# A change to a kernel

A Trainium2 kernel in raw Bass. Each change is traced through the code before it is run; then its result is given, and at the end why.

## The inputs

From the reference program:

~~~python
D_MODEL = 1024
BATCH = 1
SEQ = 512
DEPTH = 1
MIX_WIDTH = D_MODEL
MOBA_HEADS = 4
MOBA_WIDTH = MIX_WIDTH // 4
MOBA_DH = MOBA_WIDTH // MOBA_HEADS
MOBA_BLOCK = 256
MOBA_TOPK = 3
MOBA_Q_CHUNK = 16
MLSTM_HEADS = 4
MLSTM_WIDTH = MIX_WIDTH // 2
MLSTM_DV = MLSTM_WIDTH // MLSTM_HEADS
MLSTM_DQK = MLSTM_DV // 2
MLSTM_CHUNK = 64
MLSTM_CONV = 4
NSA_HEADS = 4
NSA_WIDTH = MIX_WIDTH - MOBA_WIDTH - MLSTM_WIDTH
NSA_DH = NSA_WIDTH // NSA_HEADS
NSA_CMP_LEN = 32
NSA_CMP_STRIDE = 16
NSA_CMP_HIDDEN = 256
NSA_SEL_BLOCK = 64
NSA_TOPN = 8
NSA_WINDOW = 512
NSA_Q_CHUNK = 64
D_FF = 4 * D_MODEL
NORM_EPS = 1e-6
NEG_INF = -1e30
IN_SPLITS = (
    MOBA_WIDTH, MOBA_WIDTH, MOBA_WIDTH,
    MLSTM_HEADS * MLSTM_DQK, MLSTM_HEADS * MLSTM_DQK,
    MLSTM_WIDTH, MLSTM_WIDTH,
    MLSTM_HEADS, MLSTM_HEADS,
    NSA_WIDTH,
    NSA_DH, NSA_DH, NSA_DH, NSA_DH, NSA_DH, NSA_DH,
    3 * NSA_HEADS,
)
D_IN = sum(IN_SPLITS)
kernel_name = 'hybrid_moba_mlstm_nsa_trunk'
def setup_inputs(seed: int = 0) -> dict:
    key = jax.random.key(seed)
    ks = jax.random.split(key, 14)
    f32 = jnp.float32
    def normal(k, shape, scale):
        return jax.random.normal(k, shape, f32) * scale
    qk_width = 2 * MLSTM_HEADS * MLSTM_DQK
    i_bias = normal(ks[5], (DEPTH, MLSTM_HEADS), 0.1)
    f_bias = jnp.linspace(3.0, 6.0, MLSTM_HEADS, dtype=f32)[None, :] + normal(ks[6], (DEPTH, MLSTM_HEADS), 0.1)
    return {
        'x': normal(ks[0], (BATCH, SEQ, D_MODEL), 1.0),
        'norm_g': 1.0 + normal(ks[1], (DEPTH, 4, D_MODEL), 0.02),
        'w_in': normal(ks[2], (DEPTH, D_MODEL, D_IN), D_MODEL ** -0.5),
        'mlstm_conv_w': normal(ks[3], (DEPTH, MLSTM_CONV, qk_width), MLSTM_CONV ** -0.5),
        'mlstm_conv_b': normal(ks[4], (DEPTH, qk_width), 0.02),
        'mlstm_gate_b': jnp.stack([i_bias, f_bias], axis=1),
        'nsa_cmp_pe': normal(ks[7], (DEPTH, 2, NSA_CMP_LEN, NSA_DH), 0.02),
        'nsa_cmp_w1': normal(ks[8], (DEPTH, 2, NSA_CMP_LEN * NSA_DH, NSA_CMP_HIDDEN), (NSA_CMP_LEN * NSA_DH) ** -0.5),
        'nsa_cmp_w2': normal(ks[9], (DEPTH, 2, NSA_CMP_HIDDEN, NSA_DH), NSA_CMP_HIDDEN ** -0.5),
        'head_g': 1.0 + normal(ks[10], (DEPTH, MIX_WIDTH), 0.02),
        'w_out': normal(ks[11], (DEPTH, MIX_WIDTH, D_MODEL), MIX_WIDTH ** -0.5),
        'w_mlp1': normal(ks[12], (DEPTH, D_MODEL, D_FF), D_MODEL ** -0.5),
        'w_mlp2': normal(ks[13], (DEPTH, D_FF, D_MODEL), D_FF ** -0.5),
    }
def setup_inputs(seed=0):
    import zlib
    import numpy as np
    out = dict(_drawn_inputs(seed))
    spreads = {}
    factors = {'mlstm_conv_b': 7.032, 'nsa_cmp_pe': 5.116, 'head_g': 3.844}
    for name, (base, spread) in spreads.items():
        noise = np.random.default_rng([zlib.crc32(name.encode()), seed]).standard_normal(out[name].shape)
        drawn = base * np.exp(spread * noise) if base else spread * noise
        out[name] = jnp.asarray(drawn.astype(out[name].dtype))
    for name, factor in factors.items():
        out[name] = (out[name] * factor).astype(out[name].dtype)
    return out
~~~

## The kernel

This version passes the check below. Parts that the changes do not touch are left out, as marked.

~~~python
from contextlib import ExitStack
import concourse.bass as bass
from concourse import mybir
ALU = mybir.AluOpType
ACT = mybir.ActivationFunctionType
AX = mybir.AxisListType
F32 = mybir.dt.float32
F32R = mybir.dt.float32r
BF16 = mybir.dt.bfloat16
I32 = mybir.dt.int32
P = 128
SEQ = 512
D = 1024
NT = SEQ // P
NC = D // P
DH = 64
DV = 128
HEADS = 4
FF = 4 * D
EPS = 1e-6
NEG = -1e30
CMP_STRIDE, CMP_LEN, CMP_HID = 16, 32, 256
NCMP = (SEQ - CMP_LEN) // CMP_STRIDE + 1
NP_ = NCMP + 1
MQ, MK, MV, LQ, LK, LV, LO, LI, LF, NQ, KC, VC, KSL, VSL, KWN, VWN, NG, DIN = (
    0, 256, 512, 768, 1024, 1280, 1792, 2304, 2308, 2312, 2568, 2632, 2696, 2760, 2824, 2888, 2952, 2964)
BV, BS, BW, BG, BI, BF, BN = 0, 256, 320, 384, 396, 400, 404
CHUNK = 2048
RAW = 2
C_B, C_LQ, C_LK, C_LO, C_KVS, C_NQ, C_LV, C_MQ, C_MK, C_CMP, C_WO, C_MLP = 0, 2, 3, 4, 6, 7, 8, 10, 11, 12, 16, 20
FB = 8
NB = FF // P // FB
PER_BLOCK = FB // 2 + FB // 2
NCHUNK = C_MLP + NB * PER_BLOCK
J_B, J_CONV, J_LO, J_LI, J_LF, J_KV, J_KS, J_NQ, J_GC, J_LV, J_MQ, J_MK, J_MB, J_H = (
# ... lines 36 to 44 left out
WO_BANK = [0, 6, 2, 4]
YT_BANK = [4, 5, 2, 3, 4, 5, 2, 3]
SETS = [(0, 1, 6, 7), (2, 3, 4, 5)]
# ... lines 48 to 51 left out
def build(nc, x, norm_g, w_in, conv_w, conv_b, gate_b, cmp_pe, cmp_w1, cmp_w2, head_g, w_out, w1, w2, out):
    ctx = ExitStack()
    with ctx:
        base = (nc.sbuf_base + 63) // 64 * 64
        cursor = [base]
        def at(name, shape, dt, offset):
            return nc.alloc_sbuf_tensor_at(name, shape, dt, offset=offset)
        def put(name, shape, dt):
            size = 2 if dt == BF16 else 4
            for d in shape[1:]:
                size *= d
            size = (size + 63) // 64 * 64
            cursor[0] += size
            return at(name, shape, dt, cursor[0] - size)
        raw = [put(f"raw{r}", [P, CHUNK], F32) for r in range(RAW)]
        ring_h = [put(f"ring_h{r}", [P, CHUNK], F32R) for r in range(3)]
        ring_l = [put(f"ring_l{r}", [P, CHUNK], F32R) for r in range(3)]
        o_xt = cursor[0]
        xT_h = put("xT_h", [P, NC, SEQ], F32R)
        xT_l = put("xT_l", [P, NC, SEQ], F32R)
        W = at("W", [P, HEADS, NT, NT, P], F32, o_xt)
        pT = at("pT", [P, 2, 2, NT, SEQ], F32, o_xt)
        xres = put("xres", [P, NT, D], F32)
        gain_a = put("gain_a", [P, D], F32)
        ident = put("ident", [P, P], F32)
# ... lines 77 to 80 left out
        rows = put("rows", [28, P], F32)
        cols = put("cols", [P, 28], F32)
        pe_rows = put("pe_rows", [CMP_LEN, P], F32)
        gb = put("gb", [HEADS, 2], F32)
        w2k = put("w2k", [P, 2, 2, DH], F32)
        w2v = put("w2v", [P, 2, DH], F32)
        peT = put("peT", [P, CMP_LEN], F32)
# ... lines 88 to 93 stand in the diff
        emc = put("emc", [P, NT, HEADS], F32)
        kcT = put("kcT", [P, NP_], F32)
        gel = put("gel", [P, 2, 2 * NP_], F32)
        gelr = put("gelr", [P, 2, HEADS, NP_], F32)
# ... lines 98 to 107 left out
        o_m = o_a + 32896
# ... lines 109 to 129 left out
        cexp = at("cexp", [P, NT, 4, NP_], F32, o_r)
        cexpT = at("cexpT", [P, NT, P], F32, o_r + 2048)
        vbd = at("vbd", [P, HEADS * DH], F32, o_r + 4096)
        hT_h = at("hT_h", [P, FB, SEQ], F32R, o_m)
        hT_l = at("hT_l", [P, FB, SEQ], F32R, o_m + 16384)
# ... lines 135 to 145 stand in the diff
            return ctx.enter_context(nc.semaphore(name))
        x_in = [sem(f"x_in{t}") for t in range(NT)]
        small_in = sem("small_in")
        gain0_in = sem("gain0_in")
        gain1_in, gain2_in, gain3_in = sem("gain1_in"), sem("gain2_in"), sem("gain3_in")
        raw_in = [sem(f"raw_in{r}") for r in range(RAW)]
        dup_in = sem("dup_in")
        stored = sem("stored")
        consts = sem("consts")
        hi_done, lo_done = sem("hi_done"), sem("lo_done")
# ... lines 156 to 161 stand in the diff
        read_v, read_a = sem("read_v"), sem("read_a")
        chain = sem("chain")
        conv_lin, conv_acc, conv_sig = sem("conv_lin"), sem("conv_acc"), sem("conv_sig")
# ... lines 165 to 182 left out
        yt_done, yh_ready, yl_ready = sem("yt_done"), sem("yh_ready"), sem("yl_ready")
        wo_done, o_sq, x1_ready, x1_sq, hm_ready = (sem(n) for n in ("wo_done", "o_sq", "x1_ready", "x1_sq", "hm_ready"))
        hmt_done, hmh_ready, hml_ready = sem("hmt_done"), sem("hmh_ready"), sem("hml_ready")
# ... lines 186 to 191 stand in the diff
            inside = [C_B, C_LO, C_LV, C_CMP, C_CMP + 1, C_CMP + 2, C_WO, C_WO + 1]
            if c in inside:
                return part_used, inside.index(c) + 1
            if c < C_WO:
                return job_done, {C_B + 1: J_B + 4, C_LQ: J_CONV + 2, C_LK: J_CONV + 4, C_LO + 1: J_LO + 4,
# ... lines 197 to 203 left out
            half, q = divmod(k - FB // 2, 2)
# ... lines 205 to 207 left out
        def chunk_parts(c):
# ... lines 209 to 226 left out
            if c < C_MLP:
                kset, half = divmod(c - C_WO, 2)
# ... lines 229 to 236 left out
            half, q = divmod(k - FB // 2, 2)
# ... lines 238 to 240 left out
        def size(c):
            n = chunk_parts(c)[0]
            return n * (4 if n > 256 else 8)
        def grid(t, c):
            n = chunk_parts(c)[0]
            return t[:, 0:size(c)].rearrange("p (k n) -> p k n", n=n)
        block = ctx.enter_context(nc.Block())
        @block.sync
        def _(sp):
# ... lines 250 to 255 stand in the diff
                for j, ((n0, n), src) in enumerate(parts):
                    if C_CMP <= c < C_WO:
                        dst = view[DH * j:DH * j + DH, :, :]
                    elif C_WO <= c < C_MLP:
                        kk = src.shape[1]
                        dst = view[:, k0:k0 + kk, :]
                        k0 += kk
# ... lines 263 to 273 stand in the diff
                if c == C_MLP:
                    sp.wait_ge(s_done, 2 * NT * N_NSA)
                    sp.dma_start(gain_b[:], norm_g[0, 2:3, :].to_broadcast([P, D])).then_inc(gain2_in, 16)
                if c == C_MLP + PER_BLOCK:
                    sp.wait_ge(x1_ready, NT)
# ... lines 279 to 301 stand in the diff
                                    pattern=[[-1, P]], channel_multiplier=1).then_inc(consts, 1)
            nc.gpsimd.affine_select(out=mask_c[:], in_=mask_c[:], compare_op=ALU.is_ge, fill=NEG,
                                    base=1 - CMP_LEN, pattern=[[P, NT], [0, 2], [-CMP_STRIDE, NP_]],
                                    channel_multiplier=1).then_inc(consts, 1)
            nc.gpsimd.affine_select(out=vis[:], in_=vis[:], compare_op=ALU.is_ge, fill=0.0,
                                    base=1 - CMP_LEN, pattern=[[P, NT], [-CMP_STRIDE, NP_]],
                                    channel_multiplier=1).then_inc(consts, 1)
            nc.gpsimd.affine_select(out=sel[:], in_=sel[:], compare_op=ALU.not_equal, fill=1.0, base=0,
                                    pattern=[[-1, HEADS], [0, P]], channel_multiplier=1).then_inc(consts, 1)
# ... lines 311 to 317 stand in the diff
            for h in range(HEADS):
                pool.wait_ge(w_exp, h + 1)
                for i in range(NT):
                    last = nc.gpsimd.affine_select(out=W[:, h, i, i, :], in_=W[:, h, i, i, :], compare_op=ALU.is_ge,
                                                   fill=0.0, base=0, pattern=[[1, P]], channel_multiplier=-1)
# ... lines 323 to 327 left out
            nc.gpsimd.tensor_tensor(hid[:], hid[:], rn, ALU.mult).then_inc(ml_y, 1)
            pool.wait_ge(ml_y, 1)
            yml = y[:, :, 256:768].rearrange("p t (h d) -> p t h d", h=HEADS)
            nc.gpsimd.tensor_tensor(yml, yml, hid[:], ALU.mult).then_inc(ml_y, 1)
            low_half(C_WO + 2)
            low_half(C_WO + 3)
            pool.wait_ge(nsa_rn, 1)
            rn = stat[:, R_NSA:R_NSA + 16].rearrange("p (t h o) -> p t h o", h=HEADS, o=1).to_broadcast([P, NT, HEADS, DH])
            yn = y[:, :, 768:1024].rearrange("p t (h d) -> p t h d", h=HEADS)
# ... lines 337 to 355 stand in the diff
                    act.wait_ge(ml_o, len(ML_UNITS))
                elif c >= 3:
# ... lines 358 to 378 stand in the diff
                if n == 0:
                    act.wait_ge(params_ready, 1)
                nc.scalar.activation(qkT[:, n, :], ps[:, (J_CONV + n) % 8, :], ACT.Identity,
                                     scale=cols[:, 12 + n:13 + n], bias=cols[:, 16 + n:17 + n]).then_inc(conv_lin, 1)
# ... lines 383 to 393 left out
            act.wait_ge(read_v, J_B + NT)
            nc.scalar.activation(gt[:], zB[:, :, BG:BG + 12], ACT.Sigmoid).then_inc(gates_ready, 1)
            for t in range(NT):
                act.wait_ge(job_done, J_LO + t + 1)
                nc.scalar.activation(y[:, t, 256:768], ps[:, (J_LO + t) % 8, :], ACT.Sigmoid).then_inc(read_a, 1)
# ... lines 399 to 401 left out
            act.wait_ge(job_done, J_LF + 1)
            nc.scalar.activation(g_row[:, 0, :], ps[0:HEADS, J_LF % 8, :], ACT.Abs, bias=gb[:, 1:2]).then_inc(lf_step, 1)
            act.wait_ge(lf_step, 1)
            nc.scalar.activation(g_row[:, 0, :], g_row[:, 0, :], ACT.Exp, scale=-1.0).then_inc(lf_step, 1)
            act.wait_ge(lf_step, 2)
            nc.scalar.activation(g_row[:, 0, :], g_row[:, 0, :], ACT.Ln, bias=1.0).then_inc(lf_ready, 1)
            act.wait_ge(job_done, J_KV + 1)
            for j in range(2):
                for a in range(2):
                    src = ps[DH * j:DH * j + DH, J_KV % 8, :].rearrange("p (n b) -> p b n", b=16)[:, :, a:a + NCMP]
# ... lines 412 to 517 left out
            def y_high(k):
                c = K_ORDER[k]
                act.wait_ge(yt_done, k + 1)
                nc.scalar.activation(xT_h[:, c, :], ps[:, YT_BANK[k], :], ACT.Copy,
                                     scale=cols[:, 20 + c:21 + c]).then_inc(yh_ready, 1)
# ... lines 523 to 538 left out
            def hm_high(t):
                act.wait_ge(hmt_done, t + 1)
                for b in range(2):
                    nc.scalar.activation(xT_h[:, 4 * b:4 * b + 4, t * P:(t + 1) * P],
                                         ps[:, WO_BANK[t] + b, :].rearrange("p (c q) -> p c q", c=4),
                                         ACT.Copy).then_inc(hmh_ready, 1)
            for t in range(NT):
                act.wait_ge(wo_done, 2 * t + 2)
                if t:
# ... lines 548 to 556 stand in the diff
            hm_high(NT - 2)
            hm_high(NT - 1)
            high_half(C_MLP + 1)
            high_half(C_MLP + 2)
            c = C_MLP + 3
            for b in range(NB):
                for f in range(FB):
                    n = FB * b + f
# ... lines 565 to 567 left out
                    nc.scalar.activation(relu[:, n % 2, :], ps[:, SETS[b % 2][f % 4], :], ACT.Relu).then_inc(relu_ready, 1)
                    act.wait_ge(relu_ready, n + 1)
                    nc.scalar.activation(hT_h[:, f, :], relu[:, n % 2, :], ACT.Square).then_inc(hh_ready, 1)
                    if f % 2 == 1 and c < NCHUNK:
                        high_half(c)
                        c += 1
                for q in range(FB // 2):
# ... lines 575 to 589 stand in the diff
            def link(ins):
                steps[0] += 1
                ins.then_inc(chain, 1)
                dve.wait_ge(chain, steps[0])
            def rsqrt(ss, r, n, width):
                v, a, yv = stat[:, WK:WK + n], stat[:, WK + 8:WK + 8 + n], stat[:, r:r + n]
                if n > 8:
                    v, a = wide[:, 0:n], wide[:, 16:16 + n]
                link(nc.vector.tensor_scalar(v, stat[:, ss:ss + n], 1.0 / width, EPS, ALU.mult, ALU.add))
                link(nc.vector.tensor_scalar(yv.bitcast(I32), v.bitcast(I32), -0.5, float(0x5f3759df), ALU.mult, ALU.add))
                link(nc.vector.tensor_scalar(v, v, -0.5, None, ALU.mult))
                for k in range(3):
                    if n == 1:
                        link(nc.vector.scalar_tensor_tensor(a, yv, v, yv, ALU.mult, ALU.mult))
                    else:
                        link(nc.vector.tensor_tensor(a, yv, yv, ALU.mult))
                        link(nc.vector.tensor_tensor(a, a, v, ALU.mult))
# ... lines 607 to 629 stand in the diff
            dve.wait_ge(params_t, 1)
            nc.vector.tensor_copy(cols[:], ps[:, PARAM_BANK, 0:28]).then_inc(params_ready, 1)
            nc.vector.tensor_copy(peT[:], ps[:, PARAM_BANK, 64:96]).then_inc(params_ready, 1)
            def silu(n):
                dve.wait_ge(conv_sig, n + 1)
                nc.vector.scalar_tensor_tensor(qkT[:, n, :], qkT[:, n, :], 1.0 if n < 2 else DH ** -0.5,
                                               sig[:, n % 2, :], ALU.mult, ALU.mult).then_inc(silu_done, 1)
            for n in range(4):
# ... lines 638 to 647 left out
                nc.vector.tensor_copy(stat[:, WK:WK + 1], stat[:, WK:WK + 1]).then_inc(conv_acc, 1)
# ... lines 649 to 656 left out
            dve.wait_ge(job_done, J_LI + 1)
            nc.vector.scalar_tensor_tensor(g_row[:, 1, :], ps[0:HEADS, J_LI % 8, :], gb[:, 0:1], g_row[:, 0, :],
                                           ALU.add, ALU.subtract).then_inc(read_v, 1)
# ... lines 660 to 832 left out
            for u in range(NU):
# ... lines 834 to 845 left out
                if u == 2:
                    dve.wait_ge(ml_ss, 16)
                    rsqrt(SS_ML, R_ML, 16, DV).then_inc(ml_rn, 1)
                    dve.wait_ge(ml_rn, 1)
                if g == N_NSA and i == 3:
                    dve.wait_ge(y_ss, 2)
                    rsqrt(SS_NSA, R_NSA, 16, DH).then_inc(nsa_rn, 1)
# ... lines 853 to 862 left out
            nc.vector.tensor_tensor(ym, ym, stat[:, R_MB:R_MB + 16].rearrange("p (t h o) -> p t h o", h=HEADS, o=1)
                                    .to_broadcast([P, NT, HEADS, DH]), ALU.mult).then_inc(moba_y, 1)
            for k in range(2, 8):
                y_low(k)
            def hm_low(t):
                for b in range(2):
                    dve.wait_ge(hmh_ready, 2 * t + b + 1)
                    nc.vector.tensor_tensor(xT_l[:, 4 * b:4 * b + 4, t * P:(t + 1) * P],
                                            ps[:, WO_BANK[t] + b, :].rearrange("p (c q) -> p c q", c=4),
                                            xT_h[:, 4 * b:4 * b + 4, t * P:(t + 1) * P].bitcast(F32),
# ... lines 873 to 895 stand in the diff
                    dve.wait_ge(relu_ready, n + 1)
                    nc.vector.tensor_tensor(sq[:, n % 2, :], relu[:, n % 2, :], relu[:, n % 2, :], ALU.mult).then_inc(sq_ready, 1)
                    dve.wait_ge(sq_ready, n + 1)
                    dve.wait_ge(hh_ready, n + 1)
                    nc.vector.tensor_tensor(hT_l[:, f, :], sq[:, n % 2, :], hT_h[:, f, :].bitcast(F32),
                                            ALU.subtract).then_inc(hl_ready, 1)
                for half in range(2):
                    banks = SETS[(b + 1 + half) % 2]
                    for t in range(NT):
                        n = 8 * b + 4 * half + t
                        dve.wait_ge(down_done, n + 1)
                        ya = y[:, t, 512 * half:512 * half + 512]
                        if b == 0:
                            nc.vector.tensor_copy(ya, ps[:, banks[t], :]).then_inc(acc_ready, 1)
# ... lines 910 to 924 stand in the diff
                nc.tensor.matmul(o, sh, mh, start=start, stop=False)
                nc.tensor.matmul(o, sh, ml, start=False, stop=False)
                return nc.tensor.matmul(o, sl, mh, start=False, stop=stop)
            def bank_free(n):
                if n >= 8:
                    pe.wait_ge(*reads(n - 8))
            def chunk(c):
# ... lines 932 to 952 stand in the diff
                                       wh[:, k, :], wl[:, k, :], kk == 0, kk == NC - 1)
                        if q == 1:
                            last.then_inc(job_done, 1)
                        elif t == NT - 1:
                            last.then_inc(part_used, 1)
            def feature_group(j0, c):
                wh, wl = chunk(c)
                for j in range(2):
                    bank_free(j0 + j)
                    if j0 + j == PARAM_BANK:
                        pe.wait_ge(params_ready, 2)
                    for k in range(NC):
# ... lines 965 to 977 stand in the diff
                for t in range(NT):
                    last = nc.tensor.transpose(ps[0:HEADS, job % 8, t * P:(t + 1) * P], zB[:, t, b0:b0 + HEADS], ident[:])
                last.then_inc(job_done, 1)
            feature_group(J_KV, C_KVS)
            feature_group(J_NQ, C_NQ)
            bank_free(J_GC)
            pe.wait_ge(read_v, reads(J_LF)[1])
            for k, r in enumerate((1, 0)):
                for t in range(NT):
# ... lines 987 to 993 stand in the diff
                bank_free(J_MB + h)
                nc.tensor.matmul(ps[:, (J_MB + h) % 8, :], sel[:, h, :], g_row[:, 2, :], start=True, stop=True).then_inc(job_done, 1)
            bank_free(J_H)
            for q in range(4):
                wh, wl = chunk(C_CMP + q)
# ... lines 999 to 1002 left out
                last.then_inc(job_done if q == 3 else part_used, 1)
# ... lines 1004 to 1008 left out
            last.then_inc(job_done, 1)
# ... lines 1010 to 1148 left out
            def hm_transposes(t):
                pe.wait_ge(hm_ready, t + 1)
                for c in range(NC):
                    last = nc.tensor.transpose(ps[:, WO_BANK[t] + c // 4, (c % 4) * P:(c % 4) * P + P],
                                               ow[:, t % 2, c * P:(c + 1) * P], ident[:])
                last.then_inc(hmt_done, 1)
# ... lines 1155 to 1176 left out
                pe.wait_ge(yl_ready, k + 1)
                project(0, 0, k, k + 1)
                project(0, 1, k, k + 1)
            for t in range(1, NT):
                project(t, 0, 0, NC)
                project(t, 1, 0, NC)
                if t >= 2:
                    hm_transposes(t - 2)
            hm_transposes(NT - 2)
            hm_transposes(NT - 1)
            pe.wait_ge(hml_ready, 2 * NT)
            for b in range(NB):
                c0 = C_MLP + PER_BLOCK * b
                for f in range(FB):
                    n = FB * b + f
                    wh, wl = chunk(c0 + f // 2)
                    if f >= 4:
                        pe.wait_ge(relu_ready, n - 3)
                    elif b >= 1:
                        pe.wait_ge(acc_ready, 8 * (b - 1) + f + 1)
                    for k in range(NC):
# ... lines 1198 to 1205 stand in the diff
                            if q == 0 and half == 0 and b >= 1:
                                pe.wait_ge(acc_ready, 8 * (b - 1) + 4 + t + 1)
                            if q == 0 and half == 1:
                                pe.wait_ge(relu_ready, FB * b + FB)
                            for k in range(4):
                                f = 4 * q + k
                                if t == 0 and half == 0:
                                    pe.wait_ge(hl_ready, FB * b + f + 1)
                                last = mm3(ps[:, banks[t], :], hT_h[:, f, t * P:(t + 1) * P], hT_l[:, f, t * P:(t + 1) * P],
                                           wh[:, k, :], wl[:, k, :], f == 0, f == FB - 1)
                            if q == 1:
                                last.then_inc(down_done, 1)
                            elif t == NT - 1:
                                last.then_inc(part_used, 1)
# ... lines 1220 to 1235 left out
~~~

## The check

Each version is built for the chip and then run in the instruction-level simulator with its race detector on. The run must end, and the outputs must be finite and agree with the reference within bounds. A version can fail by a data race, a semaphore race, a deadlock, NaN or inf, wrong values, a read of memory that it has not written, or a refusal by the build. The simulator fills memory that was never written with NaN and refuses most reads of bytes that still belong to an earlier tile.

## Change 1, to the kernel above

~~~diff
--- before.py
+++ after.py
@@ -88,6 +88,7 @@
         junkb = put("junkb", [P, DV], F32)
         wide = put("wide", [P, 48], F32)
         zero1 = put("zero1", [P, 1], F32)
+        eps1 = put("eps1", [P, 1], F32)
         stat = put("stat", [P, 256], F32)
         gt = put("gt", [P, NT, 12], F32)
         gcol = put("gcol", [P, NT, HEADS], F32)
@@ -135,11 +136,12 @@
         ow = at("ow", [P, 2, D], F32, o_m + 32768)
         relu = at("relu", [P, 2, SEQ], F32, o_m + 40960)
         sq = at("sq", [P, 2, SEQ], F32, o_m + 45056)
+        yg = at("yg", [P, NT, D // 2], F32, o_m + 32768)
         assert o_r + 6144 <= nc.sbuf_usable_end and o_m + 49152 <= nc.sbuf_usable_end, (o_r + 6144, nc.sbuf_usable_end)
         ps = ctx.enter_context(nc.psum_tensor("ps", [P, 8, 512], F32))
         SS_X, SS_ML, SS_NSA, SS_MB, SS_O, SS_X1, SS_Y = 0, 4, 20, 36, 52, 56, 60
         R_X, R_ML, R_NSA, R_MB, R_O, R_X1, R_Y = 68, 72, 88, 104, 120, 124, 128
-        NMAX, RSUM, WK = 132, 180, 228
+        NMAX, RSUM, WK, ROOT = 132, 180, 228, 244
         def rsum(u, m):
             return RSUM + 2 * u + m
         def sem(name):
@@ -156,6 +158,8 @@
         part_used = sem("part_used")
         x_sq, hn_ready, xt_done, xh_ready, xl_ready = (sem(n) for n in
                                                       ("x_sq", "hn_ready", "xt_done", "xh_ready", "xl_ready"))
+        lo_first = sem("lo_first")
+        eps_set, root_done = sem("eps_set"), sem("root_done")
         params_t = sem("params_t")
         params_ready = sem("params_ready")
         job_done = sem("job_done")
@@ -186,6 +190,7 @@
         up_done, relu_ready, sq_ready, hh_ready, hl_ready = (sem(n) for n in (
             "up_done", "relu_ready", "sq_ready", "hh_ready", "hl_ready"))
         down_done, acc_ready, y_sq, res_ready = sem("down_done"), sem("acc_ready"), sem("y_sq"), sem("res_ready")
+        yg_ready, ss0_ready = sem("yg_ready"), sem("ss0_ready")
         def reads(n):
             return (read_v if READER[n] == "v" else read_a), READER[:n + 1].count(READER[n])
         def released(c):
@@ -250,6 +255,8 @@
             def load_chunk(c):
                 if c >= RAW:
                     sp.wait_ge(lo_done, c - RAW + 1)
+                    if c < RAW + 2:
+                        sp.wait_ge(lo_first, c - RAW + 1)
                 view = grid(raw[c % RAW], c)
                 parts = chunk_parts(c)[1]
                 k0 = 0
@@ -263,11 +270,26 @@
                     else:
                         dst = view[:, :, n0:n0 + n]
                     sp.dma_start(dst, src).then_inc(raw_in[c % RAW], 16)
-            for t in range(NT):
+            def load_x(t):
                 sp.dma_start(xres[:, t, :], x[0, t * P:(t + 1) * P, :]).then_inc(x_in[t], 16)
-                if t == 1:
-                    load_chunk(0)
-            for c in range(1, NCHUNK):
+            load_x(0)
+            sp.dma_start(gain_a[:], norm_g[0, 0:1, :].to_broadcast([P, D])).then_inc(gain0_in, 16)
+            load_chunk(0)
+            load_x(1)
+            load_chunk(1)
+            load_x(2)
+            load_x(3)
+            sp.dma_start(rows[0:16, :], conv_w[0].rearrange("k (c p) -> (k c) p", p=P)).then_inc(small_in, 16)
+            sp.dma_start(rows[16:20, :], conv_b[0].rearrange("(c p) -> c p", p=P)).then_inc(small_in, 16)
+            sp.dma_start(rows[20:28, :], head_g[0].rearrange("(c p) -> c p", p=P)).then_inc(small_in, 16)
+            sp.dma_start(pe_rows[:].rearrange("l (j d) -> l j d", j=2), cmp_pe[0].rearrange("j l d -> l j d")).then_inc(small_in, 16)
+            with nc.allow_non_contiguous_dma(reason="eight gate biases"):
+                sp.dma_start(gb[:], gate_b[0].rearrange("j h -> h j")).then_inc(small_in, 16)
+            load_chunk(2)
+            for s in range(2):
+                sp.dma_start(w2k[:, :, s, :], cmp_w2[0, 0].rearrange("(t p) d -> p t d", p=P)).then_inc(small_in, 16)
+            sp.dma_start(w2v[:], cmp_w2[0, 1].rearrange("(t p) d -> p t d", p=P)).then_inc(small_in, 16)
+            for c in range(3, NCHUNK):
                 if c == C_WO:
                     sp.wait_ge(hn_ready, NT)
                     sp.dma_start(gain_a[:], norm_g[0, 1:2, :].to_broadcast([P, D])).then_inc(gain1_in, 16)
@@ -279,23 +301,26 @@
                     sp.dma_start(gain_a[:], norm_g[0, 3:4, :].to_broadcast([P, D])).then_inc(gain3_in, 16)
                 load_chunk(c)
             for t in range(NT):
-                sp.wait_ge(res_ready, t + 1)
-                sp.dma_start(out[0, t * P:(t + 1) * P, :], xres[:, t, :]).then_inc(stored, 16)
-            sp.wait_ge(stored, 16 * NT)
+                for k, half in enumerate((1, 0)):
+                    sp.wait_ge(res_ready, 2 * t + k + 1)
+                    h0 = 512 * half
+                    sp.dma_start(out[0, t * P:(t + 1) * P, h0:h0 + 512], xres[:, t, h0:h0 + 512]).then_inc(stored, 16)
+            sp.wait_ge(stored, 16 * 2 * NT)
         def raw_full(c):
             return 16 * sum(len(chunk_parts(k)[1]) for k in range(c % RAW, c + 1, RAW))
         @block.gpsimd
         def _(pool):
             nc.gpsimd.memset(ident[:], 0.0).then_inc(consts, 1)
+            pool.wait_ge(consts, 1)
+            nc.gpsimd.affine_select(out=ident[:], in_=ident[:], compare_op=ALU.not_equal, fill=1.0, base=0,
+                                    pattern=[[-1, P]], channel_multiplier=1).then_inc(consts, 1)
             nc.gpsimd.memset(identb[:], 0.0).then_inc(consts, 1)
             nc.gpsimd.memset(mask_s[:], 0.0).then_inc(consts, 1)
             nc.gpsimd.memset(mask_c[:], 0.0).then_inc(consts, 1)
             nc.gpsimd.memset(vis[:], 1.0).then_inc(consts, 1)
             nc.gpsimd.memset(sel[:], 0.0).then_inc(consts, 1)
             nc.gpsimd.memset(zero1[:], 0.0).then_inc(consts, 1)
-            pool.wait_ge(consts, 7)
-            nc.gpsimd.affine_select(out=ident[:], in_=ident[:], compare_op=ALU.not_equal, fill=1.0, base=0,
-                                    pattern=[[-1, P]], channel_multiplier=1).then_inc(consts, 1)
+            pool.wait_ge(consts, 8)
             nc.gpsimd.affine_select(out=identb[:], in_=identb[:], compare_op=ALU.not_equal, fill=1.0, base=0,
                                     pattern=[[-1, P]], channel_multiplier=1).then_inc(consts, 1)
             nc.gpsimd.affine_select(out=mask_s[:], in_=mask_s[:], compare_op=ALU.is_ge, fill=NEG, base=0,
@@ -311,7 +336,8 @@
             def low_half(c):
                 pool.wait_ge(hi_done, c + 1)
                 n, r = size(c), ring_slot(c)
-                nc.gpsimd.tensor_tensor(ring_l[r][:, 0:n], raw[c % RAW][:, 0:n], ring_h[r][:, 0:n].bitcast(F32),
+                n0 = n // 2 if c < 2 else 0
+                nc.gpsimd.tensor_tensor(ring_l[r][:, n0:n], raw[c % RAW][:, n0:n], ring_h[r][:, n0:n].bitcast(F32),
                                         ALU.subtract).then_inc(lo_done, 1)
             for c in range(C_WO):
                 low_half(c)
@@ -337,19 +363,12 @@
             nc.gpsimd.tensor_tensor(yn, yn, rn, ALU.mult).then_inc(nsa_y, 1)
             for c in range(C_MLP, NCHUNK):
                 low_half(c)
+            pool.wait_ge(gain3_in, 16)
+            for t in range(NT):
+                pool.wait_ge(acc_ready, 8 * (NB - 1) + t + 1)
+                nc.gpsimd.tensor_tensor(yg[:, t, :], y[:, t, 0:512], gain_a[:, 0:512], ALU.mult).then_inc(yg_ready, 1)
         @block.scalar
         def _(act):
-            act.dma_start(gain_a[:], norm_g[0, 0:1, :].to_broadcast([P, D])).then_inc(gain0_in, 16)
-            act.dma_start(rows[0:16, :], conv_w[0].rearrange("k (c p) -> (k c) p", p=P)).then_inc(small_in, 16)
-            act.dma_start(rows[16:20, :], conv_b[0].rearrange("(c p) -> c p", p=P)).then_inc(small_in, 16)
-            act.dma_start(rows[20:28, :], head_g[0].rearrange("(c p) -> c p", p=P)).then_inc(small_in, 16)
-            act.dma_start(pe_rows[:].rearrange("l (j d) -> l j d", j=2), cmp_pe[0].rearrange("j l d -> l j d")).then_inc(small_in, 16)
-            with nc.allow_non_contiguous_dma(reason="eight gate biases"):
-                act.dma_start(gb[:], gate_b[0].rearrange("j h -> h j")).then_inc(small_in, 16)
-            for s in range(2):
-                act.dma_start(w2k[:, :, s, :], cmp_w2[0, 0].rearrange("(t p) d -> p t d", p=P)).then_inc(small_in, 16)
-            act.dma_start(w2v[:], cmp_w2[0, 1].rearrange("(t p) d -> p t d", p=P)).then_inc(small_in, 16)
-            N_SMALL = 16 * 8
             def high_half(c):
                 act.wait_ge(raw_in[c % RAW], raw_full(c))
                 if c == C_WO + 3:
@@ -358,21 +377,34 @@
                     act.wait_ge(*released(ring_previous(c)))
                 n, r = size(c), ring_slot(c)
                 nc.scalar.activation(ring_h[r][:, 0:n], raw[c % RAW][:, 0:n], ACT.Copy).then_inc(hi_done, 1)
-            for t in range(NT):
+            act.wait_ge(eps_set, 1)
+            nc.scalar.activation(stat[:, ROOT + 8:ROOT + 9], eps1[:], ACT.Sqrt)
+            def root(ss, r):
+                nc.scalar.activation(stat[:, r:r + 1], stat[:, ss:ss + 1], ACT.Sqrt, scale=1.0 / D,
+                                     bias=eps1[:]).then_inc(root_done, 1)
+            def x_root(t):
                 act.wait_ge(x_in[t], 16)
-                if t:
-                    act.wait_ge(x_sq, t)
                 nc.scalar.activation(junk[:], xres[:, t, :], ACT.Square,
                                      accum_out=stat[:, SS_X + t:SS_X + t + 1]).then_inc(x_sq, 1)
-            high_half(0)
-            for t in range(NT):
+                act.wait_ge(x_sq, t + 1)
+                root(SS_X + t, ROOT + t)
+            def x_high(t):
                 act.wait_ge(xt_done, t + 1)
                 for b in range(2):
                     nc.scalar.activation(xT_h[:, 4 * b:4 * b + 4, t * P:(t + 1) * P],
                                          ps[:, 2 * t + b, :].rearrange("p (c q) -> p c q", c=4),
                                          ACT.Copy).then_inc(xh_ready, 1)
-                if t % 2 == 1:
-                    high_half(1 + t // 2)
+            x_root(0)
+            high_half(0)
+            x_high(0)
+            x_root(1)
+            high_half(1)
+            x_root(2)
+            x_high(1)
+            x_root(3)
+            x_high(2)
+            high_half(2)
+            x_high(3)
             high_half(3)
             def conv_linear(n):
                 act.wait_ge(job_done, J_CONV + n + 1)
@@ -548,9 +580,13 @@
                     act.wait_ge(x1_sq, t)
                 nc.scalar.activation(junk_w[:], ps[:, WO_BANK[t]:WO_BANK[t] + 2, :].rearrange("p b n -> p (b n)"), ACT.Square,
                                      accum_out=stat[:, SS_O + t:SS_O + t + 1]).then_inc(o_sq, 1)
+                act.wait_ge(o_sq, t + 1)
+                root(SS_O + t, ROOT + t)
                 act.wait_ge(x1_ready, t + 1)
                 nc.scalar.activation(junk_w[:], xres[:, t, :], ACT.Square,
                                      accum_out=stat[:, SS_X1 + t:SS_X1 + t + 1]).then_inc(x1_sq, 1)
+                act.wait_ge(x1_sq, t + 1)
+                root(SS_X1 + t, ROOT + NT + t)
                 if t >= 2:
                     hm_high(t - 2)
             high_half(C_MLP)
@@ -575,15 +611,19 @@
                     if c < NCHUNK:
                         high_half(c)
                         c += 1
-                    if b == NB - 1 and q % 2 == 1:
-                        half = q // 2
-                        for t in range(NT):
-                            act.wait_ge(acc_ready, 8 * b + 4 * half + t + 1)
-                            if 4 * half + t:
-                                act.wait_ge(y_sq, 4 * half + t)
-                            cc = SS_Y + 2 * t + half
-                            nc.scalar.activation(relu[:, 0, :], y[:, t, 512 * half:512 * half + 512], ACT.Square,
-                                                 accum_out=stat[:, cc:cc + 1]).then_inc(y_sq, 1)
+            for half in range(2):
+                for t in range(NT):
+                    act.wait_ge(acc_ready, 8 * (NB - 1) + 4 * half + t + 1)
+                    if 4 * half + t:
+                        act.wait_ge(y_sq, 4 * half + t)
+                    cc = SS_Y + 2 * t + half
+                    nc.scalar.activation(relu[:, 0, :], y[:, t, 512 * half:512 * half + 512], ACT.Square,
+                                         accum_out=stat[:, cc:cc + 1]).then_inc(y_sq, 1)
+                    if half:
+                        act.wait_ge(y_sq, 4 + t + 1)
+                        act.wait_ge(ss0_ready, 1)
+                        nc.scalar.activation(stat[:, ROOT + t:ROOT + t + 1], stat[:, cc:cc + 1], ACT.Sqrt, scale=1.0 / D,
+                                             bias=stat[:, SS_O + t:SS_O + t + 1]).then_inc(root_done, 1)
         @block.vector
         def _(dve):
             steps = [0]
@@ -607,23 +647,45 @@
                     if k < 2:
                         link(nc.vector.scalar_tensor_tensor(yv, a, 1.5, yv, ALU.add, ALU.mult))
                 return nc.vector.scalar_tensor_tensor(yv, a, 1.5, yv, ALU.add, ALU.mult)
+            def rsqrt1(ss, r, root, n, offset=-0.5 * EPS):
+                v, a, yv = stat[:, WK:WK + 1], stat[:, WK + 8:WK + 9], stat[:, r:r + 1]
+                dve.wait_ge(root_done, n)
+                link(nc.vector.tensor_scalar(v, stat[:, ss:ss + 1], -0.5 / D, offset, ALU.mult, ALU.add))
+                link(nc.vector.reciprocal(yv, stat[:, root:root + 1]))
+                link(nc.vector.scalar_tensor_tensor(a, yv, v, yv, ALU.mult, ALU.mult))
+                return nc.vector.scalar_tensor_tensor(yv, a, 1.5, yv, ALU.add, ALU.mult)
+            nc.vector.memset(eps1[:], EPS).then_inc(eps_set, 1)
             link(nc.vector.memset(blk_h[DH:P, :, 0, :].bitcast(F32), 0.0))
             link(nc.vector.memset(blk_h[0:DH, :, 1, :].bitcast(F32), 0.0))
             link(nc.vector.memset(lv1[:, :, :, DV:DV + 1], 1.0))
-            for t in range(NT):
-                dve.wait_ge(x_sq, t + 1)
-                link(rsqrt(SS_X + t, R_X + t, 1, D))
+            def normalise(t):
+                link(rsqrt1(SS_X + t, R_X + t, ROOT + t, t + 1))
                 if t == 0:
                     dve.wait_ge(gain0_in, 16)
                 nc.vector.scalar_tensor_tensor(y[:, t, :], xres[:, t, :], stat[:, R_X + t:R_X + t + 1], gain_a[:],
                                                ALU.mult, ALU.mult).then_inc(hn_ready, 1)
-            for t in range(NT):
+            def chunk_low(c):
+                dve.wait_ge(hi_done, c + 1)
+                n = size(c) // 2
+                nc.vector.tensor_tensor(ring_l[c][:, 0:n], raw[c][:, 0:n], ring_h[c][:, 0:n].bitcast(F32),
+                                        ALU.subtract).then_inc(lo_first, 1)
+            def x_low(t):
                 for b in range(2):
                     dve.wait_ge(xh_ready, 2 * t + b + 1)
                     nc.vector.tensor_tensor(xT_l[:, 4 * b:4 * b + 4, t * P:(t + 1) * P],
                                             ps[:, 2 * t + b, :].rearrange("p (c q) -> p c q", c=4),
                                             xT_h[:, 4 * b:4 * b + 4, t * P:(t + 1) * P].bitcast(F32),
                                             ALU.subtract).then_inc(xl_ready, 1)
+            normalise(0)
+            chunk_low(0)
+            x_low(0)
+            normalise(1)
+            chunk_low(1)
+            normalise(2)
+            x_low(1)
+            normalise(3)
+            x_low(2)
+            x_low(3)
             for t in range(NT):
                 dve.wait_ge(job_done, J_B + t + 1)
                 nc.vector.tensor_copy(zB[:, t, :], ps[:, (J_B + t) % 8, 0:BN]).then_inc(read_v, 1)
@@ -873,23 +935,39 @@
                                             ALU.subtract).then_inc(hml_ready, 1)
             for t in range(NT):
                 dve.wait_ge(o_sq, t + 1)
-                link(rsqrt(SS_O + t, R_O + t, 1, D))
                 if t == 0:
                     dve.wait_ge(gain1_in, 16)
                     dve.wait_ge(gain2_in, 16)
                 if t >= 2:
                     dve.wait_ge(hmt_done, t - 1)
-                link(nc.vector.scalar_tensor_tensor(ow[:, t % 2, :], ps[:, WO_BANK[t]:WO_BANK[t] + 2, :].rearrange("p b n -> p (b n)"),
-                                                    stat[:, R_O + t:R_O + t + 1], gain_a[:], ALU.mult, ALU.mult))
-                nc.vector.tensor_tensor(xres[:, t, :], xres[:, t, :], ow[:, t % 2, :], ALU.add).then_inc(x1_ready, 1)
-                dve.wait_ge(x1_sq, t + 1)
-                link(rsqrt(SS_X1 + t, R_X1 + t, 1, D))
+                dve.wait_ge(o_sq, t + 1)
+                link(nc.vector.tensor_tensor(ow[:, t % 2, :], ps[:, WO_BANK[t]:WO_BANK[t] + 2, :].rearrange("p b n -> p (b n)"),
+                                             gain_a[:], ALU.mult))
+                link(rsqrt1(SS_O + t, R_O + t, ROOT + t, NT + 2 * t + 1))
+                nc.vector.scalar_tensor_tensor(xres[:, t, :], ow[:, t % 2, :], stat[:, R_O + t:R_O + t + 1], xres[:, t, :],
+                                               ALU.mult, ALU.add).then_inc(x1_ready, 1)
+                if t < NT - 1 and t >= 1:
+                    hm_low(t - 1)
+                link(rsqrt1(SS_X1 + t, R_X1 + t, ROOT + NT + t, NT + 2 * t + 2))
+                dve.wait_ge(x1_ready, t + 1)
                 nc.vector.scalar_tensor_tensor(ow[:, t % 2, :], xres[:, t, :], stat[:, R_X1 + t:R_X1 + t + 1], gain_b[:],
                                                ALU.mult, ALU.mult).then_inc(hm_ready, 1)
-                if t >= 2:
-                    hm_low(t - 2)
             hm_low(NT - 2)
             hm_low(NT - 1)
+            def finish(t):
+                dve.wait_ge(acc_ready, 8 * (NB - 1) + 4 + t + 1)
+                if t == 0:
+                    dve.wait_ge(gain3_in, 16)
+                if t >= 2:
+                    dve.wait_ge(res_ready, 2 * t - 3)
+                nc.vector.tensor_tensor(sq[:, t % 2, :], y[:, t, 512:1024], gain_a[:, 512:1024], ALU.mult).then_inc(yg_ready, 1)
+                link(rsqrt1(SS_Y + 2 * t + 1, R_Y + t, ROOT + t, 3 * NT + t + 1, stat[:, SS_X1 + t:SS_X1 + t + 1]))
+                dve.wait_ge(yg_ready, NT + t + 1)
+                for half in (1, 0):
+                    src = sq[:, t % 2, :] if half else yg[:, t, :]
+                    xv = xres[:, t, 512 * half:512 * half + 512]
+                    nc.vector.scalar_tensor_tensor(xv, src, stat[:, R_Y + t:R_Y + t + 1], xv, ALU.mult, ALU.add
+                                                   ).then_inc(res_ready, 1)
             for b in range(NB):
                 for f in range(FB):
                     n = FB * b + f
@@ -910,15 +988,14 @@
                         else:
                             dve.wait_ge(acc_ready, n - 7)
                             nc.vector.tensor_tensor(ya, ps[:, banks[t], :], ya, ALU.add).then_inc(acc_ready, 1)
-            dve.wait_ge(gain3_in, 16)
-            for t in range(NT):
-                dve.wait_ge(y_sq, 4 + t + 1)
-                link(nc.vector.tensor_tensor(stat[:, SS_O + t:SS_O + t + 1], stat[:, SS_Y + 2 * t:SS_Y + 2 * t + 1],
-                                             stat[:, SS_Y + 2 * t + 1:SS_Y + 2 * t + 2], ALU.add))
-                link(rsqrt(SS_O + t, R_Y + t, 1, D))
-                link(nc.vector.scalar_tensor_tensor(ow[:, t % 2, :], y[:, t, :], stat[:, R_Y + t:R_Y + t + 1], gain_a[:],
-                                                    ALU.mult, ALU.mult))
-                nc.vector.tensor_tensor(xres[:, t, :], xres[:, t, :], ow[:, t % 2, :], ALU.add).then_inc(res_ready, 1)
+                        if b == NB - 1 and half:
+                            finish(t)
+                    if b == NB - 1 and half == 0:
+                        dve.wait_ge(y_sq, NT)
+                        ss0 = stat[:, SS_Y:SS_Y + 2 * NT].rearrange("p (t a) -> p t a", a=2)[:, :, 0]
+                        link(nc.vector.tensor_scalar(stat[:, SS_O:SS_O + NT], ss0, 1.0 / D, EPS, ALU.mult, ALU.add))
+                        link(nc.vector.tensor_scalar(stat[:, SS_X1:SS_X1 + NT], stat[:, SS_O:SS_O + NT], -0.5, None, ALU.mult))
+                        nc.vector.memset(zero1[:], 0.0).then_inc(ss0_ready, 1)
         @block.tensor
         def _(pe):
             def mm3(o, sh, sl, mh, ml, start, stop):
@@ -932,21 +1009,37 @@
                 pe.wait_ge(lo_done, c + 1)
                 r = ring_slot(c)
                 return grid(ring_h[r], c), grid(ring_l[r], c)
-            pe.wait_ge(consts, 13)
-            for t in range(NT):
+            def x_transposes(t):
                 pe.wait_ge(hn_ready, t + 1)
                 for c in range(NC):
                     last = nc.tensor.transpose(ps[:, 2 * t + c // 4, (c % 4) * P:(c % 4) * P + P], y[:, t, c * P:(c + 1) * P], ident[:])
                 last.then_inc(xt_done, 1)
-            def token_group(j0, c0, n, first):
+            def first_group():
+                pe.wait_ge(consts, 2)
+                x_transposes(0)
+                x_transposes(1)
+                for t in range(NT):
+                    pe.wait_ge(xl_ready, 2 * t + 2)
+                    for q in range(2):
+                        if t == 0:
+                            pe.wait_ge(lo_first, q + 1)
+                        wh, wl = chunk(C_B + q)
+                        for k in range(4):
+                            kk = 4 * q + k
+                            last = mm3(ps[:, (J_B + t) % 8, 0:BN], xT_h[:, kk, t * P:(t + 1) * P], xT_l[:, kk, t * P:(t + 1) * P],
+                                       wh[:, k, :], wl[:, k, :], kk == 0, kk == NC - 1)
+                        if q == 1:
+                            last.then_inc(job_done, 1)
+                        elif t == NT - 1:
+                            last.then_inc(part_used, 1)
+                        if q == 0 and t < 2:
+                            x_transposes(t + 2)
+            def token_group(j0, c0, n):
                 for q in range(2):
                     wh, wl = chunk(c0 + q)
                     for t in range(NT):
                         if q == 0:
-                            if first:
-                                pe.wait_ge(xl_ready, 2 * t + 2)
-                            else:
-                                bank_free(j0 + t)
+                            bank_free(j0 + t)
                         for k in range(4):
                             kk = 4 * q + k
                             last = mm3(ps[:, (j0 + t) % 8, 0:n], xT_h[:, kk, t * P:(t + 1) * P], xT_l[:, kk, t * P:(t + 1) * P],
@@ -965,13 +1058,14 @@
                         last = mm3(ps[:, (j0 + j) % 8, :], wh[:, k, j * P:(j + 1) * P], wl[:, k, j * P:(j + 1) * P],
                                    xT_h[:, k, :], xT_l[:, k, :], k == 0, k == NC - 1)
                     last.then_inc(job_done, 1)
-            token_group(J_B, C_B, BN, True)
+            first_group()
+            pe.wait_ge(consts, 13)
             pe.wait_ge(small_in, 16 * 8)
             nc.tensor.transpose(ps[:, PARAM_BANK, 0:28], rows[:], ident[0:28, 0:28])
             nc.tensor.transpose(ps[:, PARAM_BANK, 64:96], pe_rows[:], ident[0:32, 0:32]).then_inc(params_t, 1)
             feature_group(J_CONV, C_LQ)
             feature_group(J_CONV + 2, C_LK)
-            token_group(J_LO, C_LO, 512, False)
+            token_group(J_LO, C_LO, 512)
             pe.wait_ge(read_v, J_B + NT)
             for job, b0 in ((J_LI, BI), (J_LF, BF)):
                 bank_free(job)
@@ -987,7 +1081,7 @@
                     c = 16 * k + HEADS * t
                     last = nc.tensor.transpose(ps[:, J_GC % 8, c:c + HEADS], g_row[:, r, t * P:(t + 1) * P], ident[0:HEADS, 0:HEADS])
             last.then_inc(job_done, 1)
-            token_group(J_LV, C_LV, 512, False)
+            token_group(J_LV, C_LV, 512)
             feature_group(J_MQ, C_MQ)
             feature_group(J_MK, C_MK)
             for h in range(HEADS):
@@ -1198,8 +1292,22 @@
                         last = mm3(ps[:, SETS[b % 2][f % 4], :], wh[:, k, (f % 2) * P:(f % 2) * P + P], wl[:, k, (f % 2) * P:(f % 2) * P + P],
                                    xT_h[:, k, :], xT_l[:, k, :], k == 0, k == NC - 1)
                     last.then_inc(up_done, 1)
+                def down_tile(t, q, half, banks, wh, wl):
+                    for k in range(4):
+                        f = 4 * q + k
+                        last = mm3(ps[:, banks[t], :], hT_h[:, f, t * P:(t + 1) * P], hT_l[:, f, t * P:(t + 1) * P],
+                                   wh[:, k, :], wl[:, k, :], f == 0, f == FB - 1)
+                    return last
                 for half in range(2):
                     banks = SETS[(b + 1 + half) % 2]
+                    if b == NB - 1 and half == 1:
+                        pe.wait_ge(relu_ready, FB * b + FB)
+                        both = [chunk(c0 + FB // 2 + 2 * half + q) for q in range(2)]
+                        for t in range(NT):
+                            for q in range(2):
+                                last = down_tile(t, q, half, banks, *both[q])
+                            last.then_inc(down_done, 1)
+                        continue
                     for q in range(2):
                         wh, wl = chunk(c0 + FB // 2 + 2 * half + q)
                         for t in range(NT):
~~~

### Trace

1. Inventory, in diff order.
- New `eps1`; `yg` over `o_m + 32768`; `ROOT = 244`; semaphores `lo_first`, `eps_set`, `root_done`, `yg_ready`, `ss0_ready`.
- SP: `load_chunk` gains a `lo_first` wait; x, gain and small loads move here from ACT; output is stored in halves.
- Pool: `ident` is finished first; chunks 0 and 1 get only their upper half; the tail writes `yg`.
- ACT: Sqrt roots beside the x, O and X1 Squares and the tail's half-1 Squares; x phase interleaved; tail squares moved after the block loop.
- DVE: `rsqrt1`; interleaved x phase; reordered output-norm loop with `hm_low(t - 1)`; `finish`.
- PE: `first_group`, and a tile-major last half of the last block.

2. Constants. `ident` memset takes `consts` to 1, its select to 2, six memsets to 8, five selects to 13. PE waits for 2 before the first transpose and 13 later. Both increments up to 2 concern `ident` on one Pool queue, so the value 2 means the select. Closed.

3. Does the halved low part leave a gap? Chunk 0 has 404 columns, size 1616; DVE writes 0:808, Pool 808:1616. PE waits `lo_first` q+1 and `lo_done` c+1 before reading. Reloading raw 0 with chunk 2 waits for `lo_done` 1 and `lo_first` 1; chunk 3 waits for 2 and 2. Both low-part readers of each raw buffer are covered.

4. `stat` columns: `WK` uses 228 to 243, `ROOT + NT + t` ends at 251, the warm-up Sqrt writes 252, and the tile has 256. `eps1` is set by DVE before `act.wait_ge(eps_set, 1)` passes. `root_done` reaches 4 after x, 12 after the O and X1 pairs, 16 at the end, which agrees with `t + 1`, `NT + 2 * t + 1`, `NT + 2 * t + 2` and `3 * NT + t + 1`.

5. Can the interleaved x phase stall?
- ACT: root 0, chunk 0, `x_high(0)`, root 1, chunk 1, root 2, `x_high(1)`, root 3, `x_high(2)`, chunk 2, `x_high(3)`.
- DVE: normalise 0, low 0, `x_low(0)`, normalise 1, low 1, normalise 2, `x_low(1)`, normalise 3, `x_low(2)`, `x_low(3)`.
- PE: transposes 0 and 1, then matmuls for t=0 q=0, transposes 2, q=1, then t=1 q=0, transposes 3.
Transposes 2 need `hn_ready` 3, and DVE gives it without needing `xt_done` beyond 1. `x_high(3)` needs `xt_done` 4, which follows `xl_ready` 4, that is `x_low(1)`. Transposes 2 and 3 fill banks 4 to 7, while the first matmuls accumulate in the banks of tiles already drained. No cycle here.

6. The output-norm loop on DVE, by hand. At each t, DVE waits for `o_sq`, writes `ow`, waits for `root_done` `NT + 2t + 1`, and adds into `xres` with `.then_inc(x1_ready, 1)`. New lines follow: `if t < NT - 1 and t >= 1:` then `hm_low(t - 1)`. Only afterwards come the second `rsqrt1` and `hm_ready`.
- t=0: no `hm_low`; `x1_ready` = 1, `hm_ready` = 1.
- t=1: `x1_ready` = 2, then `hm_low(0)`, whose first line is `dve.wait_ge(hmh_ready, 2 * t + b + 1)`, so `hmh_ready` ≥ 1.
The old code called `hm_low(t - 2)` after `hm_ready`, first at t=2.

7. Who raises `hmh_ready` to 1? `hm_high(0)` on ACT. Its in-loop call is unchanged: `if t >= 2:` `hm_high(t - 2)`, at the end of the iteration. The calls after the loop are `NT - 2` and `NT - 1`, tiles 2 and 3. So tile 0 is issued at ACT t=2, after these in the same iteration: the O Square, `root(SS_O + t, ...)`, `act.wait_ge(x1_ready, t + 1)` with value 3, the X1 Square and its root.

8. Does the wait for `x1_ready` 3 pass before DVE leaves t=1? The increments of `x1_ready` shown are one per DVE iteration. Two have occurred (t=0 and t=1). The third is the `scalar_tensor_tensor` of t=2, behind `hm_low(0)` in DVE's own stream. Hence DVE waits for `hmh_ready` 1, held by ACT behind `x1_ready` 3, held by DVE. ACT at t=1 itself proceeds: it needs only `x1_ready` 2, and its X1 root raises `root_done` to 8; it then goes into t=2, raises `o_sq` to 3 and `root_done` to 9, and stops.

9. Can PE break the loop? `hm_transposes(0)` is issued after `project(2, ...)`, waits for `hm_ready` 1 (already met) and gives `hmt_done` 1. That allows `hm_high(0)` to run, but ACT never reaches it. Lines 523 to 538 are left out, between `y_high` and `hm_high`; in the printed lines only `hm_high` increments `hmh_ready`. The Trainium skill's architecture page says that each engine has its own instruction stream and that engines meet only through semaphores; nothing lets DVE take its t=2 instructions around a blocked wait. The cycle depends on no timing.

10. Remaining places, briefly.
- `yg` occupies the 8192 bytes of `ow`. Pool writes it after `acc_ready` 25 and later, beyond the last transposes of `ow`.
- `yg_ready` is raised by Pool four times and by DVE t+1 times before the wait for `NT + t + 1`, so the wait needs all of them.
- `sq` reuse at t=2 waits for `res_ready` 1, the half-1 read of tile 0.
- `finish` reads `SS_X1` as offset −0.5·(ss0/D + EPS), which matches the bias used by the Sqrt.
- The last PE half holds two chunks of a four-slot ring; its banks 2 to 5 are freed by `relu_ready` 32.
No fault is found in these.

11. Weighing. The early phase shows no printed fault and the tail looks sound, but it would not be reached. On every schedule DVE is expected to stop in `hm_low(0)` at t=1 while ACT stops at `x1_ready` 3 in t=2. The forecast is a deadlock.

Verdict before the run: it deadlocks (chance of passing: 3 in 100).

### Result

The version deadlocked.

~~~text
DeadlockException: Deadlock detected!
simulate(): machine quiescent with 63 timeline(s) still parked — deadlock:
  core 0 I-1928: parked on SemWait { wait: SyncWait { sync_type: semaphore, id: 190, ant_name: Some("hmh_ready"), wait_mode: sem_ge_imm, wait_value: Some(1), wait_reg: None }, receive_overhead_ns: 7 }
  core 0 I-200: parked on SemWait { wait: SyncWait { sync_type: semaphore, id: 115, ant_name: Some("lo_done"), wait_mode: sem_ge_imm, wait_value: Some(21), wait_reg: None }, receive_overhead_ns: 0 }
  core 0 I-372: parked on SemWait { wait: SyncWait { sync_type: semaphore, id: 114, ant_name: Some("hi_done"), wait_mode: sem_ge_imm, wait_value: Some(21), wait_reg: None }, receive_overhead_ns: 35 }
[cut]
~~~

## Trying a fix

Steps 6 to 8 found it: the first printed line, `hmh_ready` 1, matches `hm_low(0)` at t=1. The `lo_done` 21 and `hi_done` 21 waits look downstream; the message is cut. DVE must ask at t only for what ACT gives at t, namely tile `t - 2`.

~~~diff
--- before.py
+++ after.py
@@ -947,6 +947,6 @@
                 nc.vector.scalar_tensor_tensor(xres[:, t, :], ow[:, t % 2, :], stat[:, R_O + t:R_O + t + 1], xres[:, t, :],
                                                ALU.mult, ALU.add).then_inc(x1_ready, 1)
-                if t < NT - 1 and t >= 1:
-                    hm_low(t - 1)
+                if t >= 2:
+                    hm_low(t - 2)
                 link(rsqrt1(SS_X1 + t, R_X1 + t, ROOT + NT + t, NT + 2 * t + 2))
                 dve.wait_ge(x1_ready, t + 1)
~~~

At t=2 and t=3 DVE raises `x1_ready` to t+1 before `hm_low(t - 2)`, so ACT reaches `hm_high(t - 2)`; the transposes it needs wait only for `hm_ready` 1 and 2, already given. The calls after the loop cover tiles 2 and 3, so `hml_ready` still reaches `2 * NT`. The remaining risk is the tail, which the failed run never reached; its counts and reuse of `yg` and `sq` agree on paper. Chance of passing: 88 in 100.

The patched version passed the check.

The patched version passes, so the cycle is cured and the tail of change 1 ran; it was not run on a chip. The transposes named in the try also stand behind `project` on PE, whose body is left out; the pass shows that it did not block them. `hm_low(t - 2)` runs at t=2 and t=3, ahead of the second `rsqrt1`. Given up is taking tiles 0 and 1 one iteration earlier, and `hm_ready` 3 and 4 still wait behind those calls. Another place to mend is ACT's loop, with `hm_high` ahead of its `x1_ready` wait; so the try's sentence that DVE must ask at t only for what ACT gives at t names one cure and is stricter than needed.

## Why change 1 failed

The deciding rule is that a stream blocked on a semaphore issues nothing behind it: the Trainium skill's PSUM page calls the ScalarE and VectorE queues strict FIFO, and the message agrees. Before the change `hm_low(t - 2)` followed `hm_ready`, so DVE had already given the third `x1_ready` when it asked for tile 0. The Trainium skill's page on debugging hangs lists unsatisfiable semaphore waits as a cause, so a chip should hang too (not run).

The trace in hindsight. One item of step 1 is false: the x loads were already issued on SP before the change, and only the gain and small loads moved there from ACT; nothing later rests on it. Steps 6 to 8 decided it and hold. ACT's own stop in step 8 is not among the printed message lines, so that half rests on the code.

Step 5's remark about the banks rests on `J_B`, whose value is left out. Step 9 admits the left-out lines between `y_high` and `hm_high`; the first result settles that doubt, since nothing there raised `hmh_ready` to 1. The failing run got past the x phase of step 5 but never reached the tail of step 10. The patched version ran both and passed, which agrees with those steps but tests none of their points alone.

To carry over. When a change moves a wait earlier in one engine's stream, find where the other engine issues the producer, and check whether a wait ahead of that producer needs, directly or through further engines, an increment that lies behind the moved wait.
